# A change to a kernel

A Trainium2 kernel in raw Bass. Each change is traced through the code before it is run; then its result is given, and at the end why.

## The inputs

From the reference program:

~~~python
D_MODEL = 1024
BATCH = 1
SEQ = 256
DEPTH = 1
POOL_WINDOWS = (2, 4, 8, 16)
POOL_WIDTH = D_MODEL // 2
POOL_GROUP = POOL_WIDTH // len(POOL_WINDOWS)
HEAD_DIM = 64
ATTN_GROUPS = ((128, 1), (512, 4), (2048, 16))
HEADS_PER_GROUP = 4
N_HEADS = HEADS_PER_GROUP * len(ATTN_GROUPS)
ATTN_WIDTH = N_HEADS * HEAD_DIM
ATTN_OUT_WIDTH = HEADS_PER_GROUP * HEAD_DIM
ATTN_BLOCK = 128
ROT_DIM = HEAD_DIM // 4
ROPE_THETA = 500000.0
N_BRANCHES = 2
IN_WIDTH = POOL_WIDTH + 3 * ATTN_WIDTH + N_BRANCHES * D_MODEL
N_EXPERTS = 32
TOP_K = 4
D_EXPERT = D_MODEL
SWIGLU_ALPHA = 1.702
SWIGLU_LIMIT = 7.0
MOE_BLOCK = 256
DN_ALPHA = (2.0 * DEPTH) ** 0.25
DN_BETA = (8.0 * DEPTH) ** -0.25
LN_EPS = 1e-5
NEG_INF = -1e30
kernel_name = "hybrid_pool_dilated_attn_moe_deepnorm_adaln"
_drawn_inputs = setup_inputs
def setup_inputs(seed: int = 0) -> dict:
    key = jax.random.key(seed)
    ks = jax.random.split(key, 26)
    nrm = lambda k, shape, s: jax.random.normal(k, shape, jnp.float32) * s
    Dd, L = D_MODEL, DEPTH
    G = len(POOL_WINDOWS)
    x = jax.random.normal(ks[0], (BATCH, SEQ, Dd), jnp.float32)
    c = jax.random.normal(ks[1], (BATCH, Dd), jnp.float32)
    offs = jax.random.randint(ks[2], (BATCH, 1), 0, 4096, jnp.int32)
    positions = (jnp.arange(SEQ, dtype=jnp.int32)[None, :] + offs).astype(jnp.int32)
    return {
        "x": x,
        "c": c,
        "positions": positions,
        "w_ada": nrm(ks[3], (L, Dd, 6 * Dd), 0.1 * Dd ** -0.5),
        "b_ada": nrm(ks[4], (L, 6 * Dd), 0.01),
        "w_in": nrm(ks[5], (L, Dd, IN_WIDTH), Dd ** -0.5),
        "pool_w": nrm(ks[6], (L, G, POOL_GROUP, POOL_GROUP), POOL_GROUP ** -0.5),
        "pool_scale": 1.0 + nrm(ks[7], (L, POOL_WIDTH), 0.1),
        "w_pool_out": nrm(ks[8], (L, POOL_WIDTH, Dd), POOL_WIDTH ** -0.5),
        "w_attn_out": nrm(ks[9], (L, ATTN_OUT_WIDTH, Dd), ATTN_OUT_WIDTH ** -0.5),
        "w_o": nrm(ks[10], (L, Dd, Dd), DN_BETA * Dd ** -0.5),
        "ln1_g": 1.0 + nrm(ks[11], (L, Dd), 0.02),
        "ln1_b": nrm(ks[12], (L, Dd), 0.02),
        "w_router": nrm(ks[13], (L, Dd, N_EXPERTS), Dd ** -0.5),
        "b_router": nrm(ks[14], (L, N_EXPERTS), 0.01),
        "w_gate": nrm(ks[15], (L, N_EXPERTS, Dd, D_EXPERT), Dd ** -0.5),
        "b_gate": nrm(ks[16], (L, N_EXPERTS, D_EXPERT), 0.01),
        "w_up": nrm(ks[17], (L, N_EXPERTS, Dd, D_EXPERT), Dd ** -0.5),
        "b_up": nrm(ks[18], (L, N_EXPERTS, D_EXPERT), 0.01),
        "w_down": nrm(ks[19], (L, N_EXPERTS, D_EXPERT, Dd), DN_BETA * D_EXPERT ** -0.5),
        "b_down": nrm(ks[20], (L, N_EXPERTS, Dd), 0.01),
        "ln2_g": 1.0 + nrm(ks[21], (L, Dd), 0.02),
        "ln2_b": nrm(ks[22], (L, Dd), 0.02),
    }
def setup_inputs(seed=0):
    import zlib
    import numpy as np
    out = dict(_drawn_inputs(seed))
    spreads = {}
    factors = {'b_router': 3.385,
     'b_gate': 22.614,
     'b_up': 33.017,
     'b_down': 8.0,
     'ln2_g': 7.593,
     'ln2_b': 7.795}
    for name, (base, spread) in spreads.items():
        noise = np.random.default_rng([zlib.crc32(name.encode()), seed]).standard_normal(out[name].shape)
        drawn = base * np.exp(spread * noise) if base else spread * noise
        out[name] = __import__('jax').numpy.asarray(drawn.astype(out[name].dtype))
    for name, factor in factors.items():
        out[name] = (out[name] * factor).astype(out[name].dtype)
    return out
~~~

## The kernel

This version passes the check below. Parts that the changes do not touch are left out, as marked.

~~~python
import math
from contextlib import ExitStack
import numpy as np
import concourse.bass as bass
from concourse import mybir
F32 = mybir.dt.float32
BF16 = mybir.dt.bfloat16
I32 = mybir.dt.int32
U32 = mybir.dt.uint32
ALU = mybir.AluOpType
ACT = mybir.ActivationFunctionType
AX = mybir.AxisListType
P = 128
D = 1024
S = 256
NT = S // P
KT = D // P
HALF = 512
POOL_WIDTH = D // 2
POOL_WINDOWS = (2, 4, 8, 16)
PG = len(POOL_WINDOWS)
HEAD_DIM = 64
GROUPS = ((128, 1), (512, 4), (2048, 16))
NG = len(GROUPS)
HEAD_SLOTS = 4
ATTN_WIDTH = NG * HEAD_SLOTS * HEAD_DIM
QT = ATTN_WIDTH // P
ROT_DIM = HEAD_DIM // 4
ROPE_THETA = 500000.0
NE = 32
TOP_K = 4
CAP = 64
CHUNKS = S // CAP - 1
SWIGLU_ALPHA = 1.702
SWIGLU_LIMIT = 7.0
DN_ALPHA = 2.0 ** 0.25
LN_EPS = 1e-5
NEG_INF = -1e30
SLOT = 4096
SLOTS = 8
FRONT_SLOTS = 6
EXTRA = 2
UNITS = 6
BODY = 4
TURNS = NE // BODY
DVE_KT = 6
FRONT = [("ada", 0), ("ada", 1), ("ada", 2), ("ada", 3), ("in", 1), ("in", 2), ("in", 3), ("ada", 4),
         ("in", 4), ("ada", 5), ("in", 5), ("ada", 6), ("in", 0), ("ada", 7), ("in", 6), ("ada", 8),
         ("in", 7), ("ada", 9), ("in", 8), ("ada", 10), ("in", 9), ("ada", 11), ("attn_out", 0),
         ("pool_out", 0), ("o", 0), ("o", 1)]
IN_COLS = [(0, 512), (512, 1024), (1024, 1536), (1536, 2048), (2048, 2560), (2560, 2816)] + \
          [(2816 + 512 * j, 3328 + 512 * j) for j in range(4)]
SLOT_OF = {u: n % FRONT_SLOTS for n, u in enumerate(FRONT)}
TURN_OF = {u: n // FRONT_SLOTS + 1 for n, u in enumerate(FRONT)}
FILLS = [sum(n % FRONT_SLOTS == s for n in range(len(FRONT))) if s < FRONT_SLOTS else 0 for s in range(SLOTS)]
RING = [6, 7, 2, 3, 4, 5, 0, 1]
C_IDENT, C_PERM, C_TRI = 0, 128, 256
C_RANKS, C_EXPERTS, C_PICK, C_RCNT = 384, 448, 480, 512
C_FREQ, C_EPS, C_DROP1, C_DROP2, C_ONE = 576, 577, 578, 579, 580
N_CONST = 581
PADDED = NE + 2
TWO_PI_PARTS = []
# ... lines 63 to 67 left out
ROUND = 1.5 * 2.0 ** 23
# ... lines 69 to 99 left out
def layer_kernel(nc, x, c, positions, w_ada, b_ada, w_in, pool_w, pool_scale, w_pool_out, w_attn_out, w_o,
# ... lines 101 to 103 left out
    with ctx:
        def sb(name, shape, dt=F32):
            return ctx.enter_context(nc.sbuf_tensor(name, shape, dt))
        def sem(name):
            return ctx.enter_context(nc.semaphore(name))
# ... lines 109 to 112 left out
        feat_region = sb("feat_region", [P, KT * S])
# ... lines 114 to 121 left out
        small = sb("small", [P, 104])
        def view(t, start, size, dt=F32, parts=P):
            a = t[0:parts, start:start + size]
            return a if dt is F32 else a.bitcast(dt)
# ... lines 126 to 142 left out
        ln_rows = pool_region[:, :].rearrange("p (r n) -> p r n", r=2)
# ... lines 144 to 153 left out
        stats = small[:, 40:64].rearrange("p (t h s) -> p t h s", t=NT, h=2)
        moments = small[:, 64:68].rearrange("p (t s) -> p t s", t=NT)
        std, rstd = small[:, 68:70], small[:, 70:72]
        row_max, row_sum, row_inv = small[:, 72:74], small[:, 74:76], small[:, 76:78]
        pool_scale_c = small[:, 78:82]
        most_f, most_all = small[:, 82:83], small[:, 83:84]
        most_i = small[:, 84:85].bitcast(I32)
        one_bf = small[:, 85:86].bitcast(BF16)
        pick_rows = small[:, 86:102].bitcast(BF16)
        top_v = view(attn_region, 64, 16).rearrange("p (t k) -> p t k", t=NT)
        top_i = view(attn_region, 80, 16, U32).rearrange("p (t k) -> p t k", t=NT)
        top_f = view(attn_region, 96, 16).rearrange("p (t k) -> p t k", t=NT)
        top_e = view(attn_region, 112, 8).rearrange("p (t k) -> p t k", t=NT)
        top_n, top_s, top_r = (view(attn_region, 120 + 2 * k, 2) for k in range(3))
        terms = view(attn_region, 128, NT * TOP_K * NE).rearrange("p (t k e) -> p t k e", t=NT, k=TOP_K)
# ... lines 169 to 176 left out
        gate_min = view(gate_region, 3584, HALF)
        x_sel = view(feat_region, 0, HALF).rearrange("p (k r) -> p k r", k=KT)
        h = view(feat_region, 1024, HALF)
        h_t = view(feat_region, 1536, HALF).rearrange("p (c n) -> p c n", c=4)
        sig = view(acc_region, 0, HALF)
        up_c = view(acc_region, 512, HALF)
        scatter_t = view(ln_tok, 0, 512).rearrange("p (b t n) -> p b t n", b=2, t=NT)
        scatter = view(row_region, 0, NT * P).rearrange("p (t c r) -> p t c r", t=NT, c=2)
        pick_tok = view(row_region, 384, 128, BF16).rearrange("p (b t r) -> p b t r", b=2, t=NT)
        gate2_halves = view(row_region, 512, HALF)
# ... lines 187 to 190 left out
        ident = const[:, C_IDENT:C_IDENT + P]
        ranks = const[:, C_RANKS:C_RANKS + CAP]
        one = const[:, C_ONE:C_ONE + 1]
        eps = const[:, C_EPS:C_EPS + 1]
        bank = [ctx.enter_context(nc.psum_tensor(f"bank{b}", [P, HALF], F32)) for b in range(8)]
        T_BANKS = (4, 0, 1)
        G_BANK, U_BANK, Y_BANK, M_BANK = bank[4], bank[5], bank[6], bank[7]
        def slot(s):
            return ring[:, s * SLOT:(s + 1) * SLOT]
        def unit_view(u):
            s = slot(SLOT_OF[u])
            if u[0] in ("ada", "in"):
                n = HALF if u[0] == "ada" else IN_COLS[u[1]][1] - IN_COLS[u[1]][0]
                return s[:, 0:KT * n].rearrange("p (k n) -> p k n", k=KT)
            k = 2 if u[0] == "attn_out" else 4
            return s[:, 0:k * D].rearrange("p (k n) -> p k n", k=k)
        def unit_source(u):
            kind, j = u
            if kind == "ada":
                w = w_ada[0][:, HALF * j:HALF * (j + 1)]
            elif kind == "in":
                w = w_in[0][:, IN_COLS[j][0]:IN_COLS[j][1]]
            elif kind == "o":
                w = w_o[0][HALF * j:HALF * (j + 1), :]
            else:
                w = (w_attn_out if kind == "attn_out" else w_pool_out)[0]
            return w.rearrange("(k p) n -> p k n", p=P)
        expert_rows = [w[0].rearrange("e k n -> (e k) n") for w in (w_gate, w_up, w_down)]
        def expert_view(m):
            return slot(RING[m % SLOTS]).rearrange("p (k n) -> p k n", k=4)
# ... lines 221 to 223 left out
        def expert_source(expert, k):
            rows = expert_rows[k // 2][bass.ds(expert * D + HALF * (k % 2), HALF), :]
            return rows.rearrange("(p k) n -> p k n", k=4)
        def feature_cols(k):
            return slice(HALF * (k // 4) + k % 4, HALF * (k // 4 + 1), 4)
# ... lines 229 to 231 left out
        slot_landed = [sem(f"slot{s}_landed") for s in range(SLOTS)]
        pe_unit_used = sem("pe_unit_used")
# ... lines 234 to 276 left out
        weight_ready = sem("weight_ready")
        weight_t_done = sem("weight_t_done")
        weight_t_ready = sem("weight_t_ready")
        rank_done = sem("rank_done")
        tri_ready = sem("tri_ready")
        moe_chain = sem("moe_chain")
        scaled_ready = sem("scaled_ready")
        seeded = sem("seeded")
        extra_landed = [sem("extra0_landed"), sem("extra1_landed")]
        y_cleared = sem("y_cleared")
        scatter_t_cleared = sem("scatter_t_cleared")
        gate2_ready = sem("gate2_ready")
        most_f_ready = sem("most_f_ready")
# ... lines 290 to 292 left out
        scatter_ready = sem("scatter_ready")
        gather_done = sem("gather_done")
        scatter_t_done = sem("scatter_t_done")
        x_sel_ready = sem("x_sel_ready")
        scatter_t_ready = sem("scatter_t_ready")
        h_t_ready = sem("h_t_ready")
        gate_done, up_done = sem("gate_done"), sem("up_done")
        gate_min_ready = sem("gate_min_ready")
        sig_ready = sem("sig_ready")
        h_ready = sem("h_ready")
        h_t_done = sem("h_t_done")
        y_ready = sem("y_ready")
        combined = sem("combined")
        final_chain = sem("final_chain")
        final_moments = sem("final_moments")
        final_std = sem("final_std")
# ... lines 309 to 316 left out
        JOB_GATES = len(jobs)
        jobs += [(("in", 6 + n // 2), n % 2) for n in range(8)]
        JOB_POOL = len(jobs)
        def job_bank(n):
            return bank[6 + n % 2]
        def landed(eng, u):
            eng.wait_ge(slot_landed[SLOT_OF[u]], 16 * TURN_OF[u])
        block = ctx.enter_context(nc.Block())
        @block.sync
        def _(sp):
# ... lines 327 to 332 left out
            def wait_used(u):
                if u[0] == "ada" and u[1] < 4:
                    sp.wait_ge(acc_read, u[1] + 1)
                elif u[0] == "ada":
                    sp.wait_ge(acc_ready, u[1] + 1)
                elif u[0] == "in":
                    sp.wait_ge(job_done, max(n for n, (v, _) in enumerate(jobs) if v == u) + 1)
                elif u[0] == "o":
                    sp.wait_ge(mix_done, 2 * NT)
                else:
                    sp.wait_ge(branch_done, KT // 2)
# ... lines 344 to 355 left out
            def source(m):
                return expert_source(m // UNITS, m % UNITS)
            sp.wait_ge(u2_ready, 2 * NT)
            sp.dma_start(ln_rows, source(SLOTS)[:, 0:2, :]).then_inc(extra_landed[0], 16)
            sp.wait_ge(gate2_ready, 1)
            sp.dma_start(late_rows, source(SLOTS + 1)[:, 0:3, :]).then_inc(extra_landed[1], 16)
            sp.wait_ge(part_ready, 3 * NT)
            sp.dma_start(ln_tok[:, D:2 * D], source(SLOTS + 1)[:, 3, :]).then_inc(extra_landed[1], 16)
            sp.wait_ge(seeded, 2 * NT)
            sp.dma_start(x_tok[:, :, :], source(SLOTS)[:, 2:4, :]).then_inc(extra_landed[0], 16)
            for m in range(SLOTS + EXTRA, BODY * UNITS):
                before = m - EXTRA - SLOTS
                if before == SLOTS:
                    sp.wait_ge(pe_unit_used, SLOTS + 1)
                    for r, w in enumerate((ln2_g, ln2_b)):
                        sp.dma_start(ln_rows[:, r, :], w.to_broadcast([P, D])).then_inc(ld_ln2, 16)
                sp.wait_ge(pe_unit_used, before + 1 if before < SLOTS else before + EXTRA + 1)
                sp.dma_start(expert_view(m - EXTRA), source(m)) \
                  .then_inc(slot_landed[RING[(m - EXTRA) % SLOTS]], 16)
            with sp.Fori(1, TURNS) as i:
                for n in range(BODY * UNITS):
                    sp.wait_ge(pe_unit_used, i * (BODY * UNITS) + (n - SLOTS + 1))
                    sp.dma_start(expert_view(n - EXTRA), expert_source(i * BODY + n // UNITS, n % UNITS)) \
                      .then_inc(slot_landed[RING[(n - EXTRA) % SLOTS]], 16)
            sp.wait_ge(most_ready, 1)
            most = sp.value_load(most_i[0:1, :], min_val=0, max_val=S)
            with sp.If(most > CAP):
                with sp.Fori(0, NE) as e:
                    sp.wait_ge(ovf_pe, e * (6 * CHUNKS) + 1)
                    for k in range(UNITS):
                        sp.dma_start(expert_view(k), expert_source(e, k)).then_inc(ovf_landed, 16)
            for t in range(NT):
                for hf in range(2):
                    cols = slice(hf * HALF, (hf + 1) * HALF)
                    sp.wait_ge(out_ready, 2 * t + hf + 1)
                    sp.dma_start(out[0, t * P:(t + 1) * P, cols], x_tok[:, t, cols]).then_inc(out_written, 16)
            sp.wait_ge(out_written, 16 * 2 * NT)
        @block.scalar
        def _(act):
# ... lines 395 to 420 left out
            def row(j, src=bank[5]):
                act.wait_ge(acc_read, j + 1)
                r = j - 4
                nc.scalar.activation(ada_rows[:, r // 2, (r % 2) * HALF:(r % 2 + 1) * HALF], src[:, :],
                                     ACT.Copy, bias=0.0 if r // 2 == 1 else 1.0).then_inc(row_ready, 1)
# ... lines 426 to 493 left out
            def norm_std(t, k):
                act.wait_ge(moments_ready, 2 + 2 * t + k + 1)
                nc.scalar.activation(std[:, t:t + 1], moments[:, t, 1:2], ACT.Sqrt, bias=eps).then_inc(std_ready, 1)
            def u2_t_half(t, b):
                act.wait_ge(u2_t_done, 2 * t + b + 1)
                nc.scalar.activation(u_t[:, 4 * b:4 * b + 4, t * P:(t + 1) * P],
                                     bank[6 + b][:, :].rearrange("p (k t) -> p k t", k=4),
                                     ACT.Copy).then_inc(u2_t_ready, 1)
            def part(t, m):
                if (t, m) == (1, 1):
                    act.wait_ge(rest_dve_ready, 1)
                elif m > 0:
                    act.wait_ge(rest_ready, (1, 2, 0, 3)[2 * t + m - 1])
                nc.scalar.activation(u2_parts[:, m, t, :], u2[:, t, :], ACT.Copy).then_inc(part_ready, 1)
            def top_exp(t):
                act.wait_ge(top_ready, t + 1)
                nc.scalar.activation(top_e[:, t, :], top_v[:, t, 0:TOP_K], ACT.Exp, bias=top_n[:, t:t + 1],
                                     accum_out=top_s[:, t:t + 1]).then_inc(top_exp_ready, 1)
# ... lines 512 to 543 left out
                last = nc.scalar.activation(scatter_t[rows, 1],
                                            U_BANK[rows, 0:S].rearrange("p (t n) -> p t n", t=NT), ACT.Copy)
            last.then_inc(weight_t_ready, 1)
            act.wait_ge(gather_done, 1)
            nc.scalar.activation(x_sel, M_BANK[:, :].rearrange("p (k r) -> p k r", k=KT), ACT.Copy) \
              .then_inc(x_sel_ready, 1)
            with act.Fori(0, TURNS) as i:
                for j in range(BODY):
                    act.wait_ge(scatter_t_done, i * BODY + (j + 1))
                    nc.scalar.activation(scatter_t[:, j % 2], M_BANK[:, 0:S].rearrange("p (t n) -> p t n", t=NT),
                                         ACT.Copy).then_inc(scatter_t_ready, 1)
                    act.wait_ge(gate_min_ready, i * BODY + (j + 1))
                    nc.scalar.activation(sig, gate_min, ACT.Sigmoid, scale=SWIGLU_ALPHA).then_inc(sig_ready, 1)
                    act.wait_ge(gather_done, i * BODY + (j + 2))
                    nc.scalar.activation(x_sel, M_BANK[:, :].rearrange("p (k r) -> p k r", k=KT),
                                         ACT.Copy).then_inc(x_sel_ready, 1)
                    act.wait_ge(h_t_done, i * BODY + (j + 1))
                    nc.scalar.activation(h_t, G_BANK[:, :].rearrange("p (c n) -> p c n", c=4), ACT.Copy) \
                      .then_inc(h_t_ready, 1)
            act.wait_ge(most_ready, 1)
            most = act.value_load(most_i[0:1, :], min_val=0, max_val=S)
            with act.If(most > CAP):
                with act.Fori(0, NE) as e:
                    for n in range(CHUNKS):
                        act.wait_ge(ovf_pe, e * (6 * CHUNKS) + (6 * n + 2))
                        nc.scalar.activation(x_sel, M_BANK[:, :].rearrange("p (k r) -> p k r", k=KT),
                                             ACT.Copy).then_inc(ovf_act, 1)
                        act.wait_ge(ovf_pe, e * (6 * CHUNKS) + (6 * n + 3))
                        nc.scalar.activation(scatter_t[:, 0], M_BANK[:, 0:S].rearrange("p (t n) -> p t n", t=NT),
                                             ACT.Copy).then_inc(ovf_act, 1)
                        act.wait_ge(ovf_dve, e * (4 * CHUNKS) + (4 * n + 2))
                        nc.scalar.activation(sig, gate_min, ACT.Sigmoid, scale=SWIGLU_ALPHA).then_inc(ovf_act, 1)
                        act.wait_ge(ovf_pe, e * (6 * CHUNKS) + (6 * n + 5))
                        nc.scalar.activation(h_t, G_BANK[:, :].rearrange("p (c n) -> p c n", c=4), ACT.Copy) \
                          .then_inc(ovf_act, 1)
            for t in range(NT):
                act.wait_ge(final_moments, t + 1)
                nc.scalar.activation(std[:, t:t + 1], moments[:, t, 1:2], ACT.Sqrt, bias=eps).then_inc(final_std, 1)
        @block.vector
        def _(dve):
            counts = {}
            def step(ins, s=dve_chain):
                counts[s.name] = counts.get(s.name, 0) + 1
                ins.then_inc(s, 1)
                dve.wait_ge(s, counts[s.name])
            def split(raw, parts):
                step(nc.vector.tensor_copy(parts, raw))
                for drop in (C_DROP1, C_DROP2):
                    step(nc.vector.scalar_tensor_tensor(out=raw, in0=parts, scalar=const[0:96, drop:drop + 1],
                                                        in1=raw, op0=ALU.mult, op1=ALU.add))
                    step(nc.vector.tensor_copy(parts, raw), parts_ready if drop == C_DROP2 else dve_chain)
            dve.wait_ge(sig_c_ready, 1)
            step(nc.vector.tensor_tensor(c_silu, c_col, c_sig, ALU.mult), silu_ready)
            def norm(src, dst, t, n_std):
                for hf in range(2):
                    step(nc.vector.bn_stats(stats[:, t, hf, :], src[:, t, hf * HALF:(hf + 1) * HALF]))
                step(nc.vector.bn_aggr(moments[:, t, :], stats[:, t]), moments_ready)
                dve.wait_ge(std_ready, n_std)
                step(nc.vector.reciprocal(rstd[:, t:t + 1], std[:, t:t + 1]))
                return nc.vector.tensor_scalar(dst[:, t, :], src[:, t, :], moments[:, t, 0:1], rstd[:, t:t + 1],
                                               ALU.subtract, ALU.mult)
# ... lines 605 to 658 left out
            def rotate(n):
                dve.wait_ge(trig_ready, 2)
                dve.wait_ge(partner_done, n + 1)
                pair, part = qk[:, 2 * n:2 * n + 2, :], bank[2 + n % 2][:, :].rearrange("p (j t) -> p j t", j=2)
                cos2, sin2 = (a.unsqueeze(1).to_broadcast([P, 2, S]) for a in (cos, sin))
                step(nc.vector.tensor_tensor(rot_tmp, part, sin2, ALU.mult))
                step(nc.vector.tensor_tensor(pair, pair, cos2, ALU.mult))
                step(nc.vector.tensor_tensor(pair, pair, rot_tmp, ALU.add), rotated)
# ... lines 667 to 759 left out
            def pick_expert(e, b):
                col = rank1[:, :, bass.ds(e, 1)].to_broadcast([P, NT, CAP])
                return nc.vector.tensor_tensor(pick_tok[:, b], ranks.unsqueeze(1).to_broadcast([P, NT, CAP]),
                                               col, ALU.is_equal)
            twice = [P, NT, 2, CAP]
            def scatter_hits(e):
                col = rank1[:, :, bass.ds(e, 1)].unsqueeze(3).to_broadcast(twice)
                return nc.vector.tensor_tensor(scatter, ranks.unsqueeze(1).unsqueeze(1).to_broadcast(twice), col,
                                               ALU.is_equal)
            def scatter_weights(e):
                col = weight[:, :, bass.ds(e, 1)].unsqueeze(3).to_broadcast(twice)
                return nc.vector.tensor_tensor(scatter, scatter, col, ALU.mult)
            def pick_biases(e, b):
                col = const[0:96, C_PICK:C_PICK + NE + 1][:, bass.ds(e, 1)].to_broadcast([96, CAP])
                return nc.vector.tensor_scalar(pick_bias[:, b, :], col, 1.0, None, ALU.mult)
# ... lines 775 to 777 left out
            step(scatter_hits(0), moe_chain)
            scatter_weights(0).then_inc(scatter_ready, 1)
            step(nc.vector.tensor_reduce(most_f, rank1[:, :, 0:NE], AX.XY, ALU.max), most_f_ready)
            dve.wait_ge(gate2_ready, 1)
            base = counts[moe_chain.name]
            own = 3
            with dve.Fori(0, TURNS) as i:
                for j in range(BODY):
                    def chain(ins, k):
                        ins.then_inc(moe_chain, 1)
                        dve.wait_ge(moe_chain, i * (BODY * own) + (base + j * own + k + 1))
                    dve.wait_ge(gate_done, i * BODY + (j + 1))
                    nc.vector.tensor_scalar(gate_min, G_BANK[:, :], SWIGLU_LIMIT, None, ALU.min) \
                      .then_inc(gate_min_ready, 1)
                    pick_biases(i * BODY + (j + 1), (j + 1) % 2)
                    pick_expert(i * BODY + (j + 2), j % 2).then_inc(picked, 1)
                    dve.wait_ge(scatter_t_done, i * BODY + (j + 1))
                    chain(scatter_hits(i * BODY + (j + 1)), 0)
                    scatter_weights(i * BODY + (j + 1)).then_inc(scatter_ready, 1)
                    dve.wait_ge(sig_ready, i * BODY + (j + 1))
                    chain(nc.vector.tensor_tensor(sig, sig, gate_min, ALU.mult), 1)
                    dve.wait_ge(up_done, i * BODY + (j + 1))
                    chain(nc.vector.tensor_scalar(up_c, U_BANK[:, :], SWIGLU_LIMIT, -SWIGLU_LIMIT,
                                                  ALU.min, ALU.max), 2)
                    nc.vector.scalar_tensor_tensor(out=h, in0=up_c, scalar=1.0, in1=sig,
                                                   op0=ALU.add, op1=ALU.mult).then_inc(h_ready, 1)
                    dve.wait_ge(pe_unit_used, i * (BODY * UNITS) + UNITS * (j + 1))
                    nc.vector.tensor_tensor(y, Y_BANK[:, :], gate2_halves, ALU.mult).then_inc(y_ready, 1)
            dve.wait_ge(most_ready, 1)
            most = dve.value_load(most_i[0:1, :], min_val=0, max_val=S)
            own_ovf = 6
            with dve.If(most > CAP):
                with dve.Fori(0, NE) as e:
                    for n in range(CHUNKS):
                        k = [0]
                        def chain(ins):
                            k[0] += 1
                            ins.then_inc(ovf_chain, 1)
                            dve.wait_ge(ovf_chain, e * (CHUNKS * own_ovf) + (n * own_ovf + k[0]))
                        chain(nc.vector.tensor_scalar(late_rank, rank1[:, :, bass.ds(e, 1)], -float(CAP * (n + 1)),
# ... lines 818 to 830 left out
                        nc.vector.scalar_tensor_tensor(out=h, in0=up_c, scalar=1.0, in1=sig,
                                                       op0=ALU.add, op1=ALU.mult).then_inc(ovf_dve, 1)
                        dve.wait_ge(ovf_pe, e * (6 * CHUNKS) + (6 * n + 6))
                        nc.vector.tensor_tensor(y_late, Y_BANK[:, :], gate2_halves, ALU.mult).then_inc(ovf_dve, 1)
                        assert k[0] == own_ovf
            n_final = [0]
            def final(ins):
                n_final[0] += 1
                ins.then_inc(final_chain, 1)
                dve.wait_ge(final_chain, n_final[0])
            dve.wait_ge(ld_ln2, 32)
            for t in range(NT):
                for hf in range(2):
                    dve.wait_ge(combined, 2 * t + hf + 1)
                    final(nc.vector.bn_stats(stats[:, t, hf, :], bank[2 * t + hf][:, :]))
                nc.vector.bn_aggr(moments[:, t, :], stats[:, t]).then_inc(final_moments, 1)
                dve.wait_ge(final_moments, t + 1)
                for hf in range(2):
                    cols = slice(hf * HALF, (hf + 1) * HALF)
                    final(nc.vector.scalar_tensor_tensor(out=x_tok[:, t, cols], in0=bank[2 * t + hf][:, :],
                                                         scalar=moments[:, t, 0:1], in1=ln_rows[:, 0, cols],
                                                         op0=ALU.subtract, op1=ALU.mult))
                dve.wait_ge(final_std, t + 1)
                final(nc.vector.reciprocal(rstd[:, t:t + 1], std[:, t:t + 1]))
                for hf in range(2):
                    cols = slice(hf * HALF, (hf + 1) * HALF)
                    nc.vector.scalar_tensor_tensor(out=x_tok[:, t, cols], in0=x_tok[:, t, cols],
                                                   scalar=rstd[:, t:t + 1], in1=ln_rows[:, 1, cols],
                                                   op0=ALU.mult, op1=ALU.add).then_inc(out_ready, 1)
        @block.gpsimd
        def _(pool):
            count = [0]
            def step(ins):
                count[0] += 1
                ins.then_inc(pool_chain, 1)
                pool.wait_ge(pool_chain, count[0])
            nc.gpsimd.memset(b_ada_raw, 0.0).then_inc(raw_cleared, 1)
            pool.wait_ge(job_read, JOB_GATES)
            src = xp_t
            for k in range(PG):
                dst = (mixed, pool_tmp)[k % 2]
                if k == 1:
                    pool.wait_ge(ld_bias, 96)
                step(nc.gpsimd.tensor_copy(dst[:, k:PG, 0:1 << k], src[:, k:PG, 0:1 << k]))
                step(nc.gpsimd.tensor_tensor(dst[:, k:PG, 1 << k:S], src[:, k:PG, 1 << k:S],
                                             src[:, k:PG, 0:S - (1 << k)], ALU.add))
                src = dst
            for g, w in enumerate(POOL_WINDOWS):
                sums = (mixed, pool_tmp)[g % 2]
                rcnt = const[:, C_RCNT + 16 * g:C_RCNT + 16 * g + 16]
                step(nc.gpsimd.tensor_tensor(mixed[:, g, 0:16], sums[:, g, 0:16], rcnt, ALU.mult))
                step(nc.gpsimd.tensor_scalar(mixed[:, g, 16:S], sums[:, g, 16:S], 1.0 / w, None, ALU.mult))
            nc.gpsimd.tensor_tensor(mixed, mixed, xp_t, ALU.subtract).then_inc(pooled, 1)
            pool.wait_ge(merged, KT // 2)
            nc.gpsimd.memset(y, 0.0).then_inc(y_cleared, 1)
            for t, m, parts in ((0, 0, 1), (0, 1, 2), (1, 1, 4)):
                pool.wait_ge(part_ready, parts)
                pool.wait_ge(u2_t_done, 2 * (t + 1))
                nc.gpsimd.tensor_tensor(u2[:, t, :], u2[:, t, :], u2_parts[:, m, t, :], ALU.subtract) \
                  .then_inc(rest_ready, 1)
            pool.wait_ge(part_ready, 3 * NT)
            nc.gpsimd.memset(scatter_t[:, 1], 0.0).then_inc(scatter_t_cleared, 1)
            pool.wait_ge(ld_b_down, 32)
            pool.wait_ge(gate2_ready, 1)
            pool.wait_ge(weight_t_ready, 1)
            nc.gpsimd.tensor_tensor(y, y, gate2_halves, ALU.mult).then_inc(y_ready, 1)
            pool.wait_ge(most_f_ready, 1)
            nc.gpsimd.partition_all_reduce(most_all, most_f, P, bass.bass_isa.ReduceOp.max).then_inc(most_all_ready, 1)
            pool.wait_ge(most_all_ready, 1)
            nc.gpsimd.tensor_copy(most_i, most_all).then_inc(most_ready, 1)
        @block.tensor
        def _(pe):
# ... lines 903 to 928 left out
            def row(j, dst=bank[5]):
                pe.wait_ge(acc_ready, j + 1)
                if 4 < j < 10:
                    pe.wait_ge(row_ready, j - 4)
                nc.tensor.matmul(dst[:, :], one.to_broadcast([P, P]), ada_acc[:, j % 2, :],
                                 start=True, stop=False)
                nc.tensor.matmul(dst[:, :], pick_rows[0:96, j:j + 1].to_broadcast([96, P]), ada_parts[:, :],
                                 start=False, stop=True).then_inc(acc_read, 1)
# ... lines 937 to 957 left out
            def partner(n):
                pe.wait_ge(job_read, n + 1)
                if n >= 2:
                    pe.wait_ge(rotated, n - 1)
                nc.tensor.matmul(bank[2 + n % 2][:, :], const[:, C_PERM:C_PERM + P],
                                 qk[:, 2 * n:2 * n + 2, :].rearrange("p j t -> p (j t)"),
                                 start=True, stop=True).then_inc(partner_done, 1)
# ... lines 965 to 1088 left out
            def gather(b):
                for k in range(KT):
                    for t in range(NT):
                        for m in range(3):
                            last = nc.tensor.matmul(M_BANK[:, k * CAP:(k + 1) * CAP],
                                                    u2_parts[:, m, t, feature_cols(k)], pick_tok[:, b, t, :],
                                                    start=(t, m) == (0, 0), stop=(t, m) == (NT - 1, 2))
                return last
            def transpose_scatter():
                for t in range(NT):
                    last = nc.tensor.transpose(M_BANK[:, t * P:(t + 1) * P],
                                               scatter[:, t].rearrange("p c r -> p (c r)"), ident)
                return last
            def stream(dst, lhs, tiles, k0, first, last_one):
                for k in range(4):
                    for hf in range(2):
                        last = nc.tensor.matmul(dst[hf * CAP:(hf + 1) * CAP, :], lhs(k0 + k),
                                                tiles[k][:, hf * HALF:(hf + 1) * HALF],
                                                start=first and k == 0, stop=last_one and k == 3)
                return last
            def add_bias(dst, b, which):
                for hf in range(2):
                    last = nc.tensor.matmul(dst[hf * CAP:(hf + 1) * CAP, :], pick_bias[:, b, :],
                                            bias_parts[:, which, hf * HALF:(hf + 1) * HALF],
                                            start=False, stop=True)
                return last
            def ring_tiles(m):
                return [expert_view(m)[:, k, :] for k in range(4)]
            def hidden_t(kt):
                return h_t[:, kt % 4, (kt // 4) * CAP:(kt // 4 + 1) * CAP]
            def transpose_hidden():
                for k in range(4):
                    last = nc.tensor.transpose(G_BANK[:, k * P:(k + 1) * P], h[:, feature_cols(k)], ident)
                return last
            def combine(t, b, values, stop, done=None):
                for hf in range(2):
                    rows = slice(hf * CAP, (hf + 1) * CAP)
                    last = nc.tensor.matmul(bank[2 * t + hf][:, :], scatter_t[rows, b, t, :], values[rows, :],
                                            start=False, stop=stop)
                    if done is not None:
                        last.then_inc(done, 1)
                return last
            pe.wait_ge(picked, 1)
            pe.wait_ge(part_ready, 3 * NT)
            gather(0).then_inc(gather_done, 1)
            def turn(i, first):
                for j in range(BODY):
                    n0 = UNITS * j
                    b = j % 2
                    def unit_landed(k):
                        n = n0 + k
                        if first and SLOTS <= n < SLOTS + EXTRA:
                            pe.wait_ge(extra_landed[n - SLOTS], 32)
                            return
                        m = n if first and n < SLOTS else n - EXTRA
                        s = RING[m % SLOTS]
                        pe.wait_ge(slot_landed[s], i * (16 * BODY * UNITS // SLOTS) + 16 * (FILLS[s] + m // SLOTS + 1))
                    def tiles(k):
                        n = n0 + k
                        if first and SLOTS <= n < SLOTS + EXTRA:
                            return extra_tiles[n - SLOTS]
                        return ring_tiles(n if first and n < SLOTS else n - EXTRA)
                    pe.wait_ge(x_sel_ready, i * BODY + (j + 1))
                    for k in range(2):
                        unit_landed(k)
                        stream(G_BANK, lambda kt: x_sel[:, kt, :], tiles(k), 4 * k, k == 0, False) \
                            .then_inc(pe_unit_used, 1)
                    add_bias(G_BANK, b, 0).then_inc(gate_done, 1)
                    pe.wait_ge(scatter_ready, i * BODY + (j + 1))
                    transpose_scatter().then_inc(scatter_t_done, 1)
                    for k in range(2):
                        unit_landed(2 + k)
                        stream(U_BANK, lambda kt: x_sel[:, kt, :], tiles(2 + k), 4 * k, k == 0, False) \
                            .then_inc(pe_unit_used, 1)
                    add_bias(U_BANK, b, 1).then_inc(up_done, 1)
                    pe.wait_ge(scatter_t_ready, i * BODY + (j + 1))
                    pe.wait_ge(picked, i * BODY + (j + 2))
                    gather(1 - b).then_inc(gather_done, 1)
                    pe.wait_ge(h_ready, i * BODY + (j + 1))
                    transpose_hidden().then_inc(h_t_done, 1)
                    pe.wait_ge(y_ready, i * BODY + (j + 1))
                    for t in range(NT):
                        combine(t, 1 - b, y, False)
                    pe.wait_ge(h_t_ready, i * BODY + (j + 1))
                    for k in range(2):
                        unit_landed(4 + k)
                        stream(Y_BANK, hidden_t, tiles(4 + k), 4 * k, k == 0, k == 1) \
                            .then_inc(pe_unit_used, 1)
            turn(0, True)
            with pe.Fori(1, TURNS) as i:
                turn(i, False)
            pe.wait_ge(most_ready, 1)
            most = pe.value_load(most_i[0:1, :], min_val=0, max_val=S)
            with pe.If(most > CAP):
                pe.wait_ge(y_ready, NE + 1)
                pe.sem_inc(ovf_pe, 1)
                with pe.Fori(0, NE) as e:
                    pe.wait_ge(ovf_landed, e * (16 * UNITS) + 16 * UNITS)
                    for n in range(CHUNKS):
                        def act_step(k):
                            pe.wait_ge(ovf_act, e * (4 * CHUNKS) + (4 * n + k))
                        def dve_step(k):
                            pe.wait_ge(ovf_dve, e * (4 * CHUNKS) + (4 * n + k))
# ... lines 1192 to 1215 left out
INPUTS = ["x", "c", "positions", "w_ada", "b_ada", "w_in", "pool_w", "pool_scale", "w_pool_out", "w_attn_out",
          "w_o", "ln1_g", "ln1_b", "w_router", "b_router", "w_gate", "b_gate", "w_up", "b_up", "w_down", "b_down",
          "ln2_g", "ln2_b"]
def kernel(**inputs):
# ... lines 1220 to 1225 left out
    aps = [nc.dram_tensor(name, a.shape, mybir.dt.from_np(a.dtype), kind="ExternalInput").ap()
           for name, a in arrays.items()]
    out = nc.dram_tensor("out", (1, S, D), F32, kind="ExternalOutput").ap()
# ... lines 1229 to 1232 left out
~~~

## The check

Each version is built for the chip and then run in the instruction-level simulator with its race detector on. The run must end, and the outputs must be finite and agree with the reference within bounds. A version can fail by a data race, a semaphore race, a deadlock, NaN or inf, wrong values, a read of memory that it has not written, or a refusal by the build. The simulator fills memory that was never written with NaN and refuses most reads of bytes that still belong to an earlier tile. The race detector takes semaphore waits and drains, with what follows from them, as order. Queue order serves between TensorE's matmuls and transposes, except in the row-tile case below; on another engine it does not order a compute instruction's write after an earlier compute instruction's read, whatever the distance. It also counts as data races, when nothing orders them, two engines on one PSUM bank and 32-partition quadrant, reads included; two matmuls from different row tiles of one tiling mode into one bank and quadrant; and two Pool instructions in which different Q7 cores both read or both write the same 16 partitions, the cores being counted from each operand's start partition. A wait on an engine's compute instruction covers its earlier compute instructions. Most reads of SBUF or PSUM bytes last written under another tensor's name are refused, padding included.

## Change 1, to the kernel above

~~~diff
--- before.py
+++ after.py
@@ -43,6 +43,7 @@
 UNITS = 6
 BODY = 4
 TURNS = NE // BODY
+PIECES = (2, 2, 2, 4, 2, 4)
 DVE_KT = 6
 FRONT = [("ada", 0), ("ada", 1), ("ada", 2), ("ada", 3), ("in", 1), ("in", 2), ("in", 3), ("ada", 4),
          ("in", 4), ("ada", 5), ("in", 5), ("ada", 6), ("in", 0), ("ada", 7), ("in", 6), ("ada", 8),
@@ -159,6 +160,7 @@
         most_f, most_all = small[:, 82:83], small[:, 83:84]
         most_i = small[:, 84:85].bitcast(I32)
         one_bf = small[:, 85:86].bitcast(BF16)
+        sums, neg_mean, squares = small[:, 24:27], small[:, 27:28], small[:, 28:31]
         pick_rows = small[:, 86:102].bitcast(BF16)
         top_v = view(attn_region, 64, 16).rearrange("p (t k) -> p t k", t=NT)
         top_i = view(attn_region, 80, 16, U32).rearrange("p (t k) -> p t k", t=NT)
@@ -195,6 +197,7 @@
         bank = [ctx.enter_context(nc.psum_tensor(f"bank{b}", [P, HALF], F32)) for b in range(8)]
         T_BANKS = (4, 0, 1)
         G_BANK, U_BANK, Y_BANK, M_BANK = bank[4], bank[5], bank[6], bank[7]
+        last_h_banks = (G_BANK[:, 0:S], M_BANK[:, 0:S])
         def slot(s):
             return ring[:, s * SLOT:(s + 1) * SLOT]
         def unit_view(u):
@@ -280,6 +283,11 @@
         rank_done = sem("rank_done")
         tri_ready = sem("tri_ready")
         moe_chain = sem("moe_chain")
+        last_chain = sem("last_chain")
+        piece_landed = [[sem(f"last_unit{k}_piece{q}_landed") for q in range(PIECES[k])] for k in range(UNITS)]
+        last_h_ready, last_h_t_done = sem("last_h_ready"), sem("last_h_t_done")
+        last_h_t_ready = sem("last_h_t_ready")
+        act_final = sem("act_final")
         scaled_ready = sem("scaled_ready")
         seeded = sem("seeded")
         extra_landed = [sem("extra0_landed"), sem("extra1_landed")]
@@ -372,11 +380,22 @@
                 sp.wait_ge(pe_unit_used, before + 1 if before < SLOTS else before + EXTRA + 1)
                 sp.dma_start(expert_view(m - EXTRA), source(m)) \
                   .then_inc(slot_landed[RING[(m - EXTRA) % SLOTS]], 16)
-            with sp.Fori(1, TURNS) as i:
+            def load_unit(i, n):
+                sp.wait_ge(pe_unit_used, i * (BODY * UNITS) + (n - SLOTS + 1))
+                sp.dma_start(expert_view(n - EXTRA), expert_source(i * BODY + n // UNITS, n % UNITS)) \
+                  .then_inc(slot_landed[RING[(n - EXTRA) % SLOTS]], 16)
+            with sp.Fori(1, TURNS - 1) as i:
                 for n in range(BODY * UNITS):
-                    sp.wait_ge(pe_unit_used, i * (BODY * UNITS) + (n - SLOTS + 1))
-                    sp.dma_start(expert_view(n - EXTRA), expert_source(i * BODY + n // UNITS, n % UNITS)) \
-                      .then_inc(slot_landed[RING[(n - EXTRA) % SLOTS]], 16)
+                    load_unit(i, n)
+            for n in range((BODY - 1) * UNITS):
+                load_unit(TURNS - 1, n)
+            for k in range(UNITS):
+                n = (BODY - 1) * UNITS + k
+                sp.wait_ge(pe_unit_used, (TURNS - 1) * (BODY * UNITS) + (n - SLOTS + 1))
+                for q in range(PIECES[k]):
+                    rows = slice(q * (4 // PIECES[k]), (q + 1) * (4 // PIECES[k]))
+                    sp.dma_start(expert_view(n - EXTRA)[:, rows, :], expert_source(NE - 1, k)[:, rows, :]) \
+                      .then_inc(piece_landed[k][q], 16)
             sp.wait_ge(most_ready, 1)
             most = sp.value_load(most_i[0:1, :], min_val=0, max_val=S)
             with sp.If(most > CAP):
@@ -547,8 +566,8 @@
             act.wait_ge(gather_done, 1)
             nc.scalar.activation(x_sel, M_BANK[:, :].rearrange("p (k r) -> p k r", k=KT), ACT.Copy) \
               .then_inc(x_sel_ready, 1)
-            with act.Fori(0, TURNS) as i:
-                for j in range(BODY):
+            def expert_copies(i, experts):
+                for j in range(experts):
                     act.wait_ge(scatter_t_done, i * BODY + (j + 1))
                     nc.scalar.activation(scatter_t[:, j % 2], M_BANK[:, 0:S].rearrange("p (t n) -> p t n", t=NT),
                                          ACT.Copy).then_inc(scatter_t_ready, 1)
@@ -560,6 +579,19 @@
                     act.wait_ge(h_t_done, i * BODY + (j + 1))
                     nc.scalar.activation(h_t, G_BANK[:, :].rearrange("p (c n) -> p c n", c=4), ACT.Copy) \
                       .then_inc(h_t_ready, 1)
+            with act.Fori(0, TURNS - 1) as i:
+                expert_copies(i, BODY)
+            expert_copies(TURNS - 1, BODY - 1)
+            act.wait_ge(scatter_t_done, NE)
+            nc.scalar.activation(scatter_t[:, (NE - 1) % 2], M_BANK[:, 0:S].rearrange("p (t n) -> p t n", t=NT),
+                                 ACT.Copy).then_inc(scatter_t_ready, 1)
+            act.wait_ge(gate_min_ready, NE)
+            nc.scalar.activation(sig, gate_min, ACT.Sigmoid, scale=SWIGLU_ALPHA).then_inc(sig_ready, 1)
+            for q in range(2):
+                act.wait_ge(last_h_t_done, q + 1)
+                nc.scalar.activation(h_t[:, 2 * q:2 * q + 2, :],
+                                     last_h_banks[q].rearrange("p (c n) -> p c n", c=2), ACT.Copy) \
+                  .then_inc(last_h_t_ready, 1)
             act.wait_ge(most_ready, 1)
             most = act.value_load(most_i[0:1, :], min_val=0, max_val=S)
             with act.If(most > CAP):
@@ -576,9 +608,24 @@
                         act.wait_ge(ovf_pe, e * (6 * CHUNKS) + (6 * n + 5))
                         nc.scalar.activation(h_t, G_BANK[:, :].rearrange("p (c n) -> p c n", c=4), ACT.Copy) \
                           .then_inc(ovf_act, 1)
-            for t in range(NT):
-                act.wait_ge(final_moments, t + 1)
-                nc.scalar.activation(std[:, t:t + 1], moments[:, t, 1:2], ACT.Sqrt, bias=eps).then_inc(final_std, 1)
+            n_final = [0]
+            def final(ins):
+                n_final[0] += 1
+                ins.then_inc(act_final, 1)
+                act.wait_ge(act_final, n_final[0])
+            act.wait_ge(final_moments, 1)
+            nc.scalar.activation(std[:, 0:1], moments[:, 0, 1:2], ACT.Sqrt, bias=eps).then_inc(final_std, 1)
+            for hf in range(2):
+                act.wait_ge(combined, 2 + hf + 1)
+                final(nc.scalar.activation(sig, bank[2 + hf][:, :], ACT.Copy, accum_out=sums[:, hf:hf + 1]))
+            final(nc.scalar.activation(sums[:, 2:3], sums[:, 0:1], ACT.Identity, scale=-1.0 / D))
+            final(nc.scalar.activation(neg_mean, sums[:, 1:2], ACT.Identity, scale=-1.0 / D, bias=sums[:, 2:3]))
+            for hf in range(2):
+                final(nc.scalar.activation(up_c, bank[2 + hf][:, :], ACT.Square, bias=neg_mean,
+                                           accum_out=squares[:, hf:hf + 1]))
+            final(nc.scalar.activation(squares[:, 2:3], squares[:, 0:1], ACT.Identity, scale=1.0 / D, bias=eps))
+            nc.scalar.activation(std[:, 1:2], squares[:, 1:2], ACT.Sqrt, scale=1.0 / D, bias=squares[:, 2:3]) \
+              .then_inc(final_std, 1)
         @block.vector
         def _(dve):
             counts = {}
@@ -781,8 +828,8 @@
             dve.wait_ge(gate2_ready, 1)
             base = counts[moe_chain.name]
             own = 3
-            with dve.Fori(0, TURNS) as i:
-                for j in range(BODY):
+            def expert_steps(i, experts):
+                for j in range(experts):
                     def chain(ins, k):
                         ins.then_inc(moe_chain, 1)
                         dve.wait_ge(moe_chain, i * (BODY * own) + (base + j * own + k + 1))
@@ -803,6 +850,26 @@
                                                    op0=ALU.add, op1=ALU.mult).then_inc(h_ready, 1)
                     dve.wait_ge(pe_unit_used, i * (BODY * UNITS) + UNITS * (j + 1))
                     nc.vector.tensor_tensor(y, Y_BANK[:, :], gate2_halves, ALU.mult).then_inc(y_ready, 1)
+            with dve.Fori(0, TURNS - 1) as i:
+                expert_steps(i, BODY)
+            expert_steps(TURNS - 1, BODY - 1)
+            def column_pairs(tile, q):
+                return tile.rearrange("p (a k) -> p a k", k=4)[:, :, 2 * q:2 * q + 2]
+            dve.wait_ge(gate_done, NE)
+            nc.vector.tensor_scalar(gate_min, G_BANK[:, :], SWIGLU_LIMIT, None, ALU.min).then_inc(gate_min_ready, 1)
+            dve.wait_ge(sig_ready, NE)
+            nc.vector.tensor_tensor(sig, sig, gate_min, ALU.mult).then_inc(last_chain, 1)
+            dve.wait_ge(last_chain, 1)
+            dve.wait_ge(pe_unit_used, NE * UNITS - 2)
+            for q in range(2):
+                nc.vector.tensor_scalar(column_pairs(up_c, q), column_pairs(U_BANK[:, :], q),
+                                        SWIGLU_LIMIT, -SWIGLU_LIMIT, ALU.min, ALU.max).then_inc(last_chain, 1)
+                dve.wait_ge(last_chain, q + 2)
+                nc.vector.scalar_tensor_tensor(out=column_pairs(h, q), in0=column_pairs(up_c, q), scalar=1.0,
+                                               in1=column_pairs(sig, q), op0=ALU.add, op1=ALU.mult) \
+                  .then_inc(last_h_ready, 1)
+            dve.wait_ge(pe_unit_used, NE * UNITS)
+            nc.vector.tensor_tensor(y, Y_BANK[:, :], gate2_halves, ALU.mult).then_inc(y_ready, 1)
             dve.wait_ge(most_ready, 1)
             most = dve.value_load(most_i[0:1, :], min_val=0, max_val=S)
             own_ovf = 6
@@ -839,17 +906,20 @@
                 ins.then_inc(final_chain, 1)
                 dve.wait_ge(final_chain, n_final[0])
             dve.wait_ge(ld_ln2, 32)
+            for hf in range(2):
+                dve.wait_ge(combined, hf + 1)
+                final(nc.vector.bn_stats(stats[:, 0, hf, :], bank[hf][:, :]))
+            nc.vector.bn_aggr(moments[:, 0, :], stats[:, 0]).then_inc(final_moments, 1)
+            dve.wait_ge(final_moments, 1)
             for t in range(NT):
-                for hf in range(2):
-                    dve.wait_ge(combined, 2 * t + hf + 1)
-                    final(nc.vector.bn_stats(stats[:, t, hf, :], bank[2 * t + hf][:, :]))
-                nc.vector.bn_aggr(moments[:, t, :], stats[:, t]).then_inc(final_moments, 1)
-                dve.wait_ge(final_moments, t + 1)
+                if t == 1:
+                    dve.wait_ge(final_std, 2)
                 for hf in range(2):
                     cols = slice(hf * HALF, (hf + 1) * HALF)
                     final(nc.vector.scalar_tensor_tensor(out=x_tok[:, t, cols], in0=bank[2 * t + hf][:, :],
-                                                         scalar=moments[:, t, 0:1], in1=ln_rows[:, 0, cols],
-                                                         op0=ALU.subtract, op1=ALU.mult))
+                                                         scalar=moments[:, 0, 0:1] if t == 0 else neg_mean,
+                                                         in1=ln_rows[:, 0, cols],
+                                                         op0=ALU.subtract if t == 0 else ALU.add, op1=ALU.mult))
                 dve.wait_ge(final_std, t + 1)
                 final(nc.vector.reciprocal(rstd[:, t:t + 1], std[:, t:t + 1]))
                 for hf in range(2):
@@ -1106,11 +1176,11 @@
                                                 tiles[k][:, hf * HALF:(hf + 1) * HALF],
                                                 start=first and k == 0, stop=last_one and k == 3)
                 return last
-            def add_bias(dst, b, which):
+            def add_bias(dst, b, which, stop=True):
                 for hf in range(2):
                     last = nc.tensor.matmul(dst[hf * CAP:(hf + 1) * CAP, :], pick_bias[:, b, :],
                                             bias_parts[:, which, hf * HALF:(hf + 1) * HALF],
-                                            start=False, stop=True)
+                                            start=False, stop=stop)
                 return last
             def ring_tiles(m):
                 return [expert_view(m)[:, k, :] for k in range(4)]
@@ -1131,8 +1201,8 @@
             pe.wait_ge(picked, 1)
             pe.wait_ge(part_ready, 3 * NT)
             gather(0).then_inc(gather_done, 1)
-            def turn(i, first):
-                for j in range(BODY):
+            def turn(i, first, experts=BODY):
+                for j in range(experts):
                     n0 = UNITS * j
                     b = j % 2
                     def unit_landed(k):
@@ -1175,8 +1245,45 @@
                         stream(Y_BANK, hidden_t, tiles(4 + k), 4 * k, k == 0, k == 1) \
                             .then_inc(pe_unit_used, 1)
             turn(0, True)
-            with pe.Fori(1, TURNS) as i:
+            with pe.Fori(1, TURNS - 1) as i:
                 turn(i, False)
+            turn(TURNS - 1, False, BODY - 1)
+            def last_stream(dst, lhs, k, first, last_one):
+                tiles = ring_tiles((BODY - 1) * UNITS + k - EXTRA)
+                for kt in range(4):
+                    if kt % (4 // PIECES[k]) == 0:
+                        pe.wait_ge(piece_landed[k][kt // (4 // PIECES[k])], 16)
+                    if k == 4 and kt % 2 == 0:
+                        pe.wait_ge(last_h_t_ready, kt // 2 + 1)
+                    for hf in range(2):
+                        last = nc.tensor.matmul(dst[hf * CAP:(hf + 1) * CAP, :], lhs(4 * (k % 2) + kt),
+                                                tiles[kt][:, hf * HALF:(hf + 1) * HALF],
+                                                start=first and kt == 0, stop=last_one and kt == 3)
+                last.then_inc(pe_unit_used, 1)
+                return last
+            def last_gathered(kt):
+                return x_sel[:, kt, :]
+            b = (NE - 1) % 2
+            pe.wait_ge(x_sel_ready, NE)
+            for k in range(2):
+                last_stream(G_BANK, last_gathered, k, k == 0, False)
+            add_bias(G_BANK, b, 0).then_inc(gate_done, 1)
+            pe.wait_ge(scatter_ready, NE)
+            transpose_scatter().then_inc(scatter_t_done, 1)
+            last_stream(U_BANK, last_gathered, 2, True, False)
+            add_bias(U_BANK, b, 1, False)
+            last_stream(U_BANK, last_gathered, 3, False, True)
+            pe.wait_ge(scatter_t_ready, NE)
+            pe.wait_ge(y_ready, NE)
+            for q in range(2):
+                combine(q, 1 - b, y, False)
+                pe.wait_ge(last_h_ready, q + 1)
+                for kt in (2 * q, 2 * q + 1):
+                    last = nc.tensor.transpose(last_h_banks[q][:, (kt % 2) * P:(kt % 2 + 1) * P],
+                                               h[:, feature_cols(kt)], ident)
+                last.then_inc(last_h_t_done, 1)
+            for k in (4, 5):
+                last_stream(Y_BANK, hidden_t, k, k == 4, k == 5)
             pe.wait_ge(most_ready, 1)
             most = pe.value_load(most_i[0:1, :], min_val=0, max_val=S)
             with pe.If(most > CAP):
~~~

### Trace

1. The hunks in order.
- `PIECES = (2, 2, 2, 4, 2, 4)`, the DMA pieces per unit of the last expert.
- `sums`, `neg_mean`, `squares` at `small[:, 24:31]`.
- `last_h_banks`: columns 0:256 of bank 4 and of bank 7.
- Semaphores `last_chain`, 16 `piece_landed`, `last_h_ready`, `last_h_t_done`, `last_h_t_ready`, `act_final`.
- SP: loop to turns 1..6, turn 7 unrolled, last six units in pieces.
- ACT: loop to turn 6, three experts of turn 7, a special expert 31; then statistics of token tile 1 into `sums`, `neg_mean`, `squares` and `std`.
- DVE: the same peel, with h in two column-pair halves; final norm of t = 1 from `neg_mean`.
- PE: `add_bias` gains `stop`, `turn` gains `experts`, `last_stream` is new, the U bias moves between units 2 and 3, and h is transposed into two banks.

2. SP counts. Unit N = 168 + n waits for `pe_unit_used` >= 168 + n - 7. Its slot is RING[(n-2) % 8], and 24 is a multiple of 8, so the slot's previous unit is N - 8, retired at count N - 7. For n = 18 that is 179, for n = 23 it is 184. Expert 30 brings the count to 186, so none of these depends on expert 31. Pieces: PIECES 2 gives rows 0:2 and 2:4, PIECES 4 gives single rows; each piece has its own semaphore reaching 16.

3. PE tiles. `ring_tiles((BODY - 1) * UNITS + k - EXTRA)` is m = 16 + k, and SP writes `expert_view(n - EXTRA)` = 16 + k. The wait `kt % (4 // PIECES[k]) == 0` picks piece kt // 2 or kt. Feature index `4 * (k % 2) + kt` is 0..3 for k = 0, 2, 4 and 4..7 for 1, 3, 5, as `stream` had it. The last loop trip i = 6, then `turn(7, False, 3)`, keeps `slot_landed` formulas: units n up to 17 come from `load_unit`, which increments those same semaphores.

4. Are expert 31's inputs prepared? ACT's first x_sel copy plus experts 0..30 give `x_sel_ready` = 32, the PE's wait. `scatter_ready` is 1 + 31 = 32, and expert 30's DVE step writes scatter for index 31 and `pick_biases(31, 1)`; b = 31 % 2 = 1. The bias write precedes `h_ready` 31 on DVE, which the PE took in expert 30. `y_ready` 32 is one from Pool plus 31 from DVE. The dropped picks and gather for experts 32 and 33 were padding.

5. U_BANK. Unit 2 starts both 64-partition halves, the bias adds with start False, unit 3 adds and stops. Does DVE read before unit 3? `dve.wait_ge(pe_unit_used, NE * UNITS - 2)` is 190 = 186 + 4, reached by the last matmul of unit 3. The Trainium skill states that matmuls complete in program order, so both halves are written. The lost `up_done` is awaited in the printed lines only by `expert_steps`, which ends at 31.

6. G_BANK and M_BANK as h targets. G_BANK is read by DVE for `gate_min`; the transpose waits for `last_h_ready` 1, a later DVE instruction. M_BANK is read by ACT for `scatter_t`; the PE waits `scatter_t_ready` 32 first. ACT copies G_BANK for q = 0 while the PE writes M_BANK, a different bank. DVE reads only U_BANK then. No bank is shared.

7. Column pairs. `feature_cols(kt)` takes columns kt, kt + 4, and so on; `column_pairs(h, q)` covers 2q and 2q + 1. So transposes 0 and 1 read exactly half 0. While the PE reads half 0, DVE writes half 1: interleaved words, but disjoint bytes. `up_c` halves are likewise disjoint, and `last_chain` runs 1, 2, 3 against waits 1, q + 2. The earlier readers of h are PE transposes of expert 30, covered by 190; earlier up_c readers on DVE are covered through `h_ready` 31 and `gate_done` 32.

8. h_t. ACT q = 0 fills c = 0, 1 and q = 1 fills c = 2, 3. In unit 4 the PE waits `last_h_t_ready` 1 at kt = 0 and 2 at kt = 2; unit 5 reads from all four chunks after. Expert 30's reads of h_t precede `last_h_t_done` on the PE queue. `scatter_t[:, 1]` is overwritten after `scatter_t_done` 32, later than expert 30's combine of that half; expert 31's combine, `combine(q, 1 - b, y, False)`, uses half 0, expert 30's.

9. Circular waits? PE reaches 190 needing only ring data, x_sel and scatter. DVE needs `gate_done` 32, then `sig_ready` 32 from ACT, which needs `scatter_t_done` 32, issued before the U streams. Then h, transposes, copies and units 4, 5 follow one another; DVE's y waits 192. The combines read old y earlier on the PE queue than 192. No cycle appears.

10. Overflow branch. Removed from ACT is the 33rd x_sel copy. M_BANK's last ACT read is now the h copy, covered by `last_h_t_ready` 2. `pe.wait_ge(y_ready, NE + 1)` is met by 1 + 32. DVE's scatter rewrite follows 192. Lines 1192 to 1215 are left out, and the final combines' waits lie there.

11. ACT statistics. `combined` 3 and 4 gate banks 2 and 3, read by ACT while DVE reads banks 0 and 1. DVE touches 2 and 3 only after `final_std` 2, the final ACT instruction. `sig` and `up_c` scratch: their DVE readers precede y, on which the combines depend. `act_final` steps 1 to 7 order sums, mean, squares and eps term. Mean is -(s0 + s1)/1024; the root is of (q0 + q1)/1024 + eps. DVE then uses `ALU.add` with `neg_mean`: x - mean, correct.

12. Are new ACT operands legal? PSUM inputs, fp32 SBUF outputs, [P, 1] bias and `accum_out` as in `top_exp`; Square and Identity are activations. All of sums 0:2, 2, `neg_mean`, squares are written before being read, under `small`. Columns 24:31 of `small` may hold an early view defined in left-out lines; ACT's write comes after every engine's main work, so only a late reader would matter, and none is printed.

13. `final_moments` is now 1 in all, and both waits ask 1. `final_std` is 1 then 2 from one engine. DVE's x_tok write for t = 1 follows `final_std` 2, thus `combined` 4. Chains count from one engine each.

14. The riskiest new access is DVE writing half 1 of h beside PE transposes of half 0; the column arithmetic of step 7 closes it. Remaining doubt lies in hidden lines on `small` and the combine tail. No printed line fails, so a pass is the forecast.

Verdict before the run: it passes the check (chance of passing: 84 in 100).

### Result

The version passed the check. It also gave the right result on a Trainium2 chip.

## Why change 1 passed

A near version failed with a data race:

~~~text
RaceCondition: Single-core race (core 0)
READ(feat_region) without proper synchronization with prior op WRITE(feat_region) which is Activation instruction #237, but this READ is only synchronized with Activation instructions through #236.
Prior Instruction I-706 : ACT Activation wait:S[last_h_t_done]>=2 out=[dt.float32@feat_region_set+1792:[[2048, 128], [1, 256]]] in=[dt.float32@bank7_set:[[512, 128], [1, 256]], 0, 1, 0] func=ActivationFunctionType.Copy  update:S[last_h_t_ready]++1
[cut]
~~~

From that version to this one:

~~~diff
--- before.py
+++ after.py
@@ -861,5 +861,5 @@
             nc.vector.tensor_tensor(sig, sig, gate_min, ALU.mult).then_inc(last_chain, 1)
             dve.wait_ge(last_chain, 1)
-            dve.wait_ge(up_done, NE)
+            dve.wait_ge(pe_unit_used, NE * UNITS - 2)
             for q in range(2):
                 nc.vector.tensor_scalar(column_pairs(up_c, q), column_pairs(U_BANK[:, :], q),
@@ -1254,4 +1254,6 @@
                     if kt % (4 // PIECES[k]) == 0:
                         pe.wait_ge(piece_landed[k][kt // (4 // PIECES[k])], 16)
+                    if k == 4 and kt % 2 == 0:
+                        pe.wait_ge(last_h_t_ready, kt // 2 + 1)
                     for hf in range(2):
                         last = nc.tensor.matmul(dst[hf * CAP:(hf + 1) * CAP, :], lhs(4 * (k % 2) + kt),
@@ -1272,6 +1274,4 @@
             add_bias(U_BANK, b, 1, False)
             last_stream(U_BANK, last_gathered, 3, False, True)
-            pe.wait_ge(pe_unit_used, NE * UNITS - 2)
-            pe.sem_inc(up_done, 1)
             pe.wait_ge(scatter_t_ready, NE)
             pe.wait_ge(y_ready, NE)
@@ -1284,5 +1284,4 @@
                 last.then_inc(last_h_t_done, 1)
             for k in (4, 5):
-                pe.wait_ge(last_h_t_ready, k - 3)
                 last_stream(Y_BANK, hidden_t, k, k == 4, k == 5)
             pe.wait_ge(most_ready, 1)
~~~

The change most easily breaks at `h_t`, now filled by two ScalarE copies instead of one. Copy q writes `h_t[:, 2 * q:2 * q + 2, :]`. Unit 4 reads `lhs(4 * (k % 2) + kt)`, features 0 to 3, and `hidden_t` takes `h_t[:, kt % 4, ...]`, so this one unit needs both copies. `if k == 4 and kt % 2 == 0: pe.wait_ge(last_h_t_ready, kt // 2 + 1)` waits for 1 before kt = 0 and for 2 before kt = 2. Unit 5 follows on the same queue with both copies done.

The near version waited `last_h_t_ready, k - 3` per unit: 1 before unit 4, 2 only before unit 5. Its message names the second copy, #237, from bank7 to feat_region+1792, which is 1536 + 256, chunks 2 and 3 of `h_t`. The read was covered only through #236. The reader is cut from the message; it is likely unit 4's matmul at kt = 2.

The deciding rule comes from the check and the message: a read on another engine needs a wait that reaches the write it reads. The split of `h_t` comes from the code. This version passed in the simulator and on the chip.

The trace in hindsight. Step 8 decided it: copy q = 1 fills c = 2, 3, and the PE waits for 2 at kt = 2, which is the wait whose coarser form raced. Step 14 ranked the h halves as the riskiest access, while the near version broke at `h_t`; step 8 had closed that place. Steps 10 and 11 rested on the left-out combine tail, and step 12 on possible early views of `small`; the pass on simulator and chip settles these doubts for this run. The overflow branch is not shown to have been taken, so it counts as not run.

To carry over. When one producer copy is split into several, list which pieces each consumer instruction reads and check that its wait count reaches the last of them; a wait per weight unit need not match a split of the other operand.
